# A change to a kernel

A Trainium2 kernel in Tile for eight cores. Each change is traced through the code before it is run; then its result is given, and at the end why.

## The inputs

From the reference program:

~~~python
D_MODEL = 1024
BATCH = 1
SEQ = 2048
DEPTH = 1
D_MIX = D_MODEL
A_HEADS = 4
A_HEAD_DIM = 128
A_WIDTH = A_HEADS * A_HEAD_DIM
CONV_K = 4
CHUNK = 64
B_Q_HEADS = 8
B_KV_HEADS = 2
B_HEAD_DIM = 64
B_GROUP = B_Q_HEADS // B_KV_HEADS
B_WIDTH = B_Q_HEADS * B_HEAD_DIM
B_KV_WIDTH = B_KV_HEADS * B_HEAD_DIM
WINDOW = 128
BLOCK = 128
IN_SIZES = (A_WIDTH, A_WIDTH, A_WIDTH, A_WIDTH, A_HEADS, A_HEADS,
            B_WIDTH, B_KV_WIDTH, B_KV_WIDTH, B_WIDTH)
IN_COLS = sum(IN_SIZES)
DEEPNORM_ALPHA = (2 * DEPTH) ** 0.25
DEEPNORM_BETA = (8 * DEPTH) ** -0.25
LN_EPS = 1e-5
RMS_EPS = 1e-6
L2_EPS = 1e-6
kernel_name = "hybrid_deltanet_swa_sink_alibi_deepnorm"
_drawn_inputs = setup_float32
def setup_float32(seed: int = 0) -> dict:
    key = jax.random.key(0)
    ks = jax.random.split(key, 10)
    x = jax.random.normal(ks[0], (BATCH, SEQ, D_MODEL), jnp.float32)
    col_scale = np.concatenate([
        np.ones(2 * A_WIDTH), np.full(A_WIDTH, DEEPNORM_BETA), np.ones(A_WIDTH + 2 * A_HEADS),
        np.ones(B_WIDTH + B_KV_WIDTH), np.full(B_KV_WIDTH, DEEPNORM_BETA), np.ones(B_WIDTH)]).astype(np.float32)
    w_in = jax.random.normal(ks[1], (DEPTH, D_MODEL, IN_COLS), jnp.float32) * (D_MODEL ** -0.5) * jnp.asarray(col_scale)
    conv_w = jax.random.normal(ks[2], (DEPTH, CONV_K, 3 * A_WIDTH), jnp.float32) * (CONV_K ** -0.5)
    a_log = jnp.log(jax.random.uniform(ks[3], (DEPTH, A_HEADS), jnp.float32, 1.0, 16.0))
    dt = jnp.exp(jax.random.uniform(ks[4], (DEPTH, A_HEADS), jnp.float32, math.log(1e-3), math.log(1e-1)))
    dt_bias = dt + jnp.log(-jnp.expm1(-dt))
    norm_w = 1.0 + 0.02 * jax.random.normal(ks[5], (DEPTH, A_HEAD_DIM), jnp.float32)
    sinks = 0.5 * jax.random.normal(ks[6], (DEPTH, B_Q_HEADS), jnp.float32)
    w_out = jax.random.normal(ks[7], (DEPTH, D_MIX, D_MODEL), jnp.float32) * (D_MIX ** -0.5) * DEEPNORM_BETA
    ln_g = 1.0 + 0.02 * jax.random.normal(ks[8], (DEPTH, D_MODEL), jnp.float32)
    ln_b = 0.02 * jax.random.normal(ks[9], (DEPTH, D_MODEL), jnp.float32)
    return {"x": x, "w_in": w_in, "conv_w": conv_w, "a_log": a_log, "dt_bias": dt_bias,
            "norm_w": norm_w, "sinks": sinks, "w_out": w_out, "ln_g": ln_g, "ln_b": ln_b}
def setup_float32(seed=0):
    import zlib
    import numpy as np
    out = dict(_drawn_inputs(seed))
    spreads = {}
    factors = {'norm_w': 23.83, 'sinks': 36.698, 'ln_g': 8.98, 'ln_b': 8.558}
    for name, (base, spread) in spreads.items():
        noise = np.random.default_rng([zlib.crc32(name.encode()), seed]).standard_normal(out[name].shape)
        drawn = base * np.exp(spread * noise) if base else spread * noise
        out[name] = __import__('jax').numpy.asarray(drawn.astype(out[name].dtype))
    for name, factor in factors.items():
        out[name] = (out[name] * factor).astype(out[name].dtype)
    return out
def setup_inputs():
    return {k: jnp.asarray(v).astype(jnp.bfloat16) for k, v in setup_float32(0).items()}
~~~

## The kernel

This version passes the check below.

~~~python
import contextlib
import numpy as np
import ml_dtypes
import concourse.bass as bass
import concourse.tile as tile
from concourse import mybir
from concourse.libnrt import PhysicalAddress
from concourse.replica_groups import get_dma_mask_from_physical, logical_to_physical_core_id
BF = mybir.dt.bfloat16
F32 = mybir.dt.float32
ACT = mybir.ActivationFunctionType
ALU = mybir.AluOpType
AX = mybir.AxisListType
PS = bass.MemoryType.PSUM
ALPHA = 2.0 ** 0.25
C_Q, C_K, C_V, C_ZA, C_B, C_QB, C_KB, C_VB, C_ZB, C_END = 0, 512, 1024, 1536, 2048, 2056, 2568, 2696, 2824, 3336
def input_shard_spec():
    return {}
def _tables():
    bf = ml_dtypes.bfloat16
    i = np.arange(128)
    lev = np.zeros((128, 5, 32), np.float32)
    s, c = (i % 32)[:, None], np.arange(32)[None, :]
    for n in range(5):
        b = 1 << n
        lev[:, n] = (s // (2 * b) == c // (2 * b)) & ((s // b) % 2 == 0) & ((c // b) % 2 == 1)
    q, k = i[:, None], i[None, :]
    big = -2.0 ** 30
    prev = np.where(k > q, -(q + 128.0 - k), big)
    cur = np.where(k <= q, -(q - k + 0.0), big)
    none = np.full((128, 128), big)
    dist = np.concatenate([np.concatenate([none, cur], 1), np.concatenate([prev, cur], 1)])
    return dict(lev=lev.astype(bf), dist=dist.astype(bf),
                flag=np.concatenate([np.zeros((128, 1)), np.ones((128, 1))]).astype(np.float32))
def kernel(tc, ins, outs):
    nc = tc.nc
    dram = {k: nc.inline_tensor(np.ascontiguousarray(v), name="tbl_" + k) for k, v in _tables().items()}
    x, w_in, conv_w = ins["x"], ins["w_in"], ins["conv_w"]
    out = outs[0]
    pid = nc.partition_id()
    PE, DVE, AC, PL, SP = nc.tensor, nc.vector, nc.scalar, nc.gpsimd, nc.sync
    with contextlib.ExitStack() as st:
        cst = st.enter_context(tc.tile_pool(name="cst", bufs=1))
        wk = st.enter_context(tc.tile_pool(name="wk", bufs=2))
        ps = st.enter_context(tc.tile_pool(name="ps", bufs=2, space=PS))
        pj = st.enter_context(tc.tile_pool(name="pj", bufs=4, space=PS))
        def P(tag, shape, name, dt=F32):
            if tag == "pj":
                return pj.tile(shape, dt, tag=tag, name=name)
            return ps.tile(shape, dt, tag=tag, name=name)
        def C(shape, name, dt=BF):
            return cst.tile(shape, dt, name=name)
        wo = C([128, 8, 1024], "wo")
        big = C([128, 4096], "big")
        w_sb = C([128, 8, C_END], "w_sb")
        wv = w_in[0].rearrange("(k p) c -> p k c", p=128)
        def wload(c0, c1):
            SP.dma_start(w_sb[:, :, c0:c1], wv[:, :, c0:c1])
        AC.dma_start(w_sb[:, 0:4, C_K:C_K + 256], wv[:, 0:4, C_K:C_K + 256])
        cw = C([48, 128], "cw")
        AC.dma_start(cw[:], conv_w[0].rearrange("j (t p) -> (j t) p", p=128))
        AC.preload_act_table_set("natural_log_exp_and_others")
        x_nat = C([128, 3, 1024], "x_nat")
        xr = x[0]
        for b in range(2):
            SP.dma_start(x_nat[:, 1 + b, :], xr[bass.ds(pid * 256 + 128 * b, 128), :])
        flag = C([128, 1], "flag", F32)
        SP.dma_start(flag[:], dram["flag"][bass.ds((pid > 0) * 128, 128), :])
        start = nc.s_assert_within((pid > 0) * (pid * 256 - 128), 0, 1664)
        SP.dma_start(x_nat[:, 0, :], xr[bass.ds(start, 128), :])
        SP.dma_start(w_sb[:, 4:8, C_K:C_K + 256], wv[:, 4:8, C_K:C_K + 256])
        w_ab = C([128, 8, 8], "w_ab")
        SP.dma_start(w_ab[:], wv[:, :, C_B:C_B + 8])
        def bcast(src, n, name, eng):
            t = C([128, n], name)
            eng.dma_start(t[:], src.partition_broadcast(128))
            return t
        alog = bcast(ins["a_log"][0], 4, "alog", AC)
        dtb = bcast(ins["dt_bias"][0], 4, "dtb", AC)
        sinks = bcast(ins["sinks"][0], 8, "sinks", AC)
        nw = C([128, 1], "nw")
        AC.dma_start(nw[:], ins["norm_w"][0].rearrange("(p o) -> p o", o=1))
        wload(C_K + 256, C_V)
        lev = C([128, 5, 32], "lev")
        SP.dma_start(lev[:], dram["lev"][:])
        dist = C([128, 2, 256], "dist")
        SP.dma_start(dist[:, 1], dram["dist"][128:256, :])
        SP.dma_start(dist[:, 0], dram["dist"][bass.ds((pid > 0) * 128, 128), :])
        for c0 in (C_V, C_V + 256):
            wload(c0, c0 + 256)
        wload(C_KB, C_ZB)
        wload(C_Q, C_Q + 512)
        wload(C_QB, C_KB)
        wload(C_ZB, C_END)
        wload(C_ZA, C_B)
        wov = ins["w_out"][0].rearrange("(t p) d -> p t d", p=128)
        SP.dma_start(wo[:, 4:8], wov[:, 4:8])
        lng = bcast(ins["ln_g"][0], 1024, "lng", SP)
        lnb = bcast(ins["ln_b"][0], 1024, "lnb", SP)
        st.enter_context(tc.manual_schedule(engines={mybir.EngineType.PE, mybir.EngineType.Activation}))
        zerob = C([128, 512], "zerob")
        PL.memset(zerob[:], 0.0)
        onesb = C([128, 128], "onesb")
        DVE.memset(onesb[:], 1.0)
        identb = C([128, 128], "identb")
        PL.affine_select(identb[:], onesb[:], [[1, 128]], ALU.is_equal, 0.0, base=0, channel_multiplier=-1)
        utri = C([128, 128], "utri")
        PL.affine_select(utri[:], onesb[:], [[1, 128]], ALU.is_ge, 0.0, base=0, channel_multiplier=-1)
        maskn = C([128, 128], "maskn", F32)
        PL.memset(maskn[:], 0.0)
        PL.affine_select(maskn[:], maskn[:], [[1, 128]], ALU.is_ge, -1e30, base=0, channel_multiplier=-1)
        meanb = C([128, 128], "meanb")
        DVE.memset(meanb[:], 1.0 / 128)
        eps = C([128, 3], "eps", F32)
        for j, v in enumerate((1e-6, 1e-5, 5.12e-10)):
            DVE.memset(eps[:, j:j + 1], v)
        Um = C([128, 8, 128], "Um")
        PL.memset(Um[:], 0.0)
        T64 = C([128, 8, 64], "T64")
        PL.memset(T64[:], 0.0)
        Ic = C([128, 32], "Ic")
        for q in range(4):
            qs = slice(32 * q, 32 * q + 32)
            PL.tensor_copy(Ic[qs], identb[qs, qs])
        vbb = C([128, 3, 2, 65], "vbb")
        PL.memset(vbb[:], 1.0)
        swap = C([128, 128], "swap")
        PL.tensor_copy(swap[:, 0:64], identb[:, 64:128])
        PL.tensor_copy(swap[:, 64:128], identb[:, 0:64])
        a_hi = float(np.float32(ml_dtypes.bfloat16(ALPHA)))
        aI = C([128, 2, 128], "aI")
        PL.tensor_scalar(aI[:, 0], identb[:], a_hi, None, ALU.mult)
        PL.tensor_scalar(aI[:, 1], identb[:], ALPHA - a_hi, None, ALU.mult)
        pwarm = P("pj", [128, 512], "pwarm")
        def warm(n):
            for _ in range(n):
                PE.matmul(pwarm[:], zerob[:, 0:128], zerob[:], start=True, stop=True)
        warm(7)
        pw = P("pj", [128, 48], "pw", BF)
        cwf = C([128, 48], "cwf", F32)
        diag_kv = wo[:, 0:4].rearrange("p t d -> p (t d)").rearrange("p (t j m) -> p t j m", t=8, j=4)
        diag_q = C([128, 4, 4, 128], "diag_q")
        def diag(t):
            return diag_q[:, t] if t < 4 else diag_kv[:, t - 4]
        def pool_diag(ts):
            for t in ts:
                for j in range(4):
                    PL.tensor_scalar(diag(t)[:, j], identb[:], cwf[:, 12 * j + t:12 * j + t + 1], None, ALU.mult)
        xT = C([128, 8, 384], "xT")
        for b in (1, 2, 0):
            for hf in range(2):
                pt = P(("dn", "po")[hf], [128, 4, 128], "pxt", BF)
                for k in range(4):
                    if k == 0 and b == 1:
                        warm(1)
                    PE.transpose(pt[:, k], x_nat[:, b, 512 * hf + 128 * k:512 * hf + 128 * k + 128], identb[:])
                if b == 1 and hf == 1:
                    PE.transpose(pw[:], cw[:], identb[0:48, 0:48])
                    DVE.tensor_copy(cwf[:], pw[:])
                dst = xT[:, 4 * hf:4 * hf + 4, 128 * b:128 * b + 128]
                if b == 0:
                    if hf:
                        DVE.tensor_scalar(dst, pt[:], flag[:, 0:1], None, ALU.mult)
                    else:
                        AC.activation(dst, pt[:], ACT.Copy, scale=flag[:, 0:1])
                elif hf:
                    DVE.tensor_copy(dst, pt[:])
                else:
                    AC.copy(dst, pt[:])
        for j in range(4):
            DVE.tensor_scalar(diag(4)[:, j], identb[:], cwf[:, 12 * j + 4:12 * j + 5], None, ALU.mult)
        pool_diag((8, 9, 10, 11))
        bias = C([128, 2, 2, 2, 2, 256], "bias")
        for b in range(2):
            for h in range(8):
                PL.tensor_scalar(bias[:, b, h // 4, h % 2, (h // 2) % 2], dist[:, b], 2.0 ** (-(h + 1)), None, ALU.mult)
        pool_diag((0, 1, 2, 3))
        nsink = C([128, 8], "nsink", F32)
        nwf = C([128, 1], "nwf", F32)
        qkvT = C([128, 12, 256], "qkvT")
        sq = C([128, 4, 256], "sq")
        pend = []
        def finish(t, acc):
            e = wk.tile([128, 256], F32, name="ez")
            AC.activation(e[:], acc, ACT.Tanh, scale=0.5)
            DVE.scalar_tensor_tensor(qkvT[:, t], e[:], 1.0, acc, ALU.add, ALU.mult)
            if 4 <= t < 8:
                DVE.tensor_tensor(sq[:, t - 4], qkvT[:, t], qkvT[:, t], ALU.mult)
        def conv(t, hT):
            pc = P("pj", [128, 256], "pc")
            for j in range(4):
                PE.matmul(pc[:], diag(t)[:, j], hT[:, j:j + 256], start=j == 0, stop=j == 3)
            finish(t, pc[:])
        def flush():
            while pend:
                conv(*pend.pop(0))
        def proj(t):
            ph = P("pj", [128, 259], "ph")
            for k in range(8):
                PE.matmul(ph[:], w_sb[:, k, 128 * t:128 * t + 128], xT[:, k, 125:384], start=k == 0, stop=k == 7)
            flush()
            hT = wk.tile([128, 260], BF, name="hT")
            (AC.copy if t in (1, 3, 4, 7) or t >= 8 else DVE.tensor_copy)(hT[:, 0:259], ph[:])
            pend.append((t, hT))
        kb = C([128, 384], "kb")
        kw = C([128, 384], "kw")
        qb = C([128, 4, 256], "qb")
        gz = C([128, 8, 256], "gz")
        def f_kb():
            pk = P("pj", [128, 384], "pkb")
            for k in range(8):
                PE.matmul(pk[:], w_sb[:, k, C_KB:C_VB], xT[:, k, :], start=k == 0, stop=k == 7)
            flush()
            DVE.tensor_copy(kb[:], pk[:])
        def f_vb():
            pv = P("pj", [128, 3, 128], "pvb")
            for b in range(3):
                for k in range(8):
                    PE.matmul(pv[:, b], xT[:, k, 128 * b:128 * b + 128], w_sb[:, k, C_VB:C_ZB], start=k == 0, stop=k == 7)
            DVE.tensor_scalar(vbb[:, :, :, 0:64], pv[:].rearrange("p b (k d) -> p b k d", k=2), 0.5, None, ALU.mult)
            pk = P("pj", [128, 384], "pkw")
            PE.matmul(pk[:], swap[:], kb[:], start=True, stop=True)
            AC.copy(kw[:], pk[:])
        def f_qb(i):
            pq = P("pj", [128, 256], "pqb")
            for k in range(8):
                PE.matmul(pq[:], w_sb[:, k, C_QB + 128 * i:C_QB + 128 * i + 128], xT[:, k, 128:384], start=k == 0, stop=k == 7)
            flush()
            AC.activation(qb[:, i], pq[:], ACT.Copy, scale=0.125)
        def f_z(t):
            pz = P("pj", [128, 256], "pzg")
            for k in range(8):
                c0 = C_ZA + 128 * t if t < 4 else C_ZB + 128 * (t - 4)
                PE.matmul(pz[:], w_sb[:, k, c0:c0 + 128], xT[:, k, 128:384], start=k == 0, stop=k == 7)
            flush()
            ez = wk.tile([128, 256], F32, name="ez")
            AC.activation(ez[:], pz[:], ACT.Tanh, scale=0.5)
            DVE.scalar_tensor_tensor(gz[:, t], ez[:], 1.0, pz[:], ALU.add, ALU.mult)
            if t < 4:
                PL.tensor_scalar(gz[:, t], gz[:, t], nwf[:, 0:1], None, ALU.mult)
        yT = C([128, 8, 256], "yT")
        swa = {}
        ytok = C([128, 2, 512], "ytok")
        later = []
        def D(key=None):
            for e in [e for e in later if key in (None, e[0])]:
                later.remove(e)
                e[1]()
        def f_s(b, kv):
            D()
            swa[b, kv] = [wk.tile([128, 4, 256], BF, name="Pn"), wk.tile([128, 4], F32, name="nm"), None]
            Pn, nm, _ = swa[b, kv]
            ss = [P("pj", [128, 2, 256], "s") for _ in range(2)]
            for g in range(2):
                PE.matmul(ss[g][:], identb[:], bias[:, b, kv, g], start=True, stop=False)
            for i2 in range(2):
                for g in range(2):
                    ks = kb if g == kv else kw
                    PE.matmul(ss[g][:, i2], qb[64 * g:64 * g + 64, 2 * kv + i2, 128 * b:128 * b + 128], ks[64 * g:64 * g + 64, 128 * b:128 * b + 256], start=False, stop=i2 == 1)
            for g in range(2):
                j = 2 * g
                mx = wk.tile([128, 2], F32, name="mx")
                DVE.tensor_reduce(mx[:], ss[g][:], AX.X, ALU.max)
                DVE.scalar_tensor_tensor(nm[:, j:j + 2], mx[:], -1.0, nsink[:, 4 * kv + j:4 * kv + j + 2], ALU.mult, ALU.min)
                for i2 in range(2):
                    later.append(((b, kv), lambda g=g, j=j, i2=i2: AC.activation(Pn[:, j + i2], ss[g][:, i2], ACT.Exp, bias=nm[:, j + i2:j + i2 + 1])))
        def f_t(b, kv):
            D((b, kv))
            Pn, nm, _ = swa[b, kv]
            pp = P("po" if b == 0 else "pj", [128, 2, 4, 128], "pp", BF)
            for kbk in range(2):
                for j in range(4):
                    PE.transpose(pp[:, kbk, j], Pn[:, j, 128 * kbk:128 * kbk + 128], identb[:])
            PT = wk.tile([128, 2, 4, 128], BF, name="PT")
            AC.copy(PT[:], pp[:])
            swa[b, kv][2] = PT
            DVE.tensor_tensor(nm[:], nm[:], nsink[:, 4 * kv:4 * kv + 4], ALU.subtract)
            AC.activation(nm[:], nm[:], ACT.Exp)
        def f_v(b, kv):
            Pn, nm, PT = swa[b, kv]
            pO = P("po" if b == 0 else "pj", [128, 4, 65], "pO")
            for j in range(4):
                for kbk in range(2):
                    PE.matmul(pO[:, j], PT[:, kbk, j], vbb[:, b + kbk, kv], start=kbk == 0, stop=kbk == 1)
            den = wk.tile([128, 4], F32, name="den")
            DVE.tensor_tensor(den[:], pO[:, :, 64], nm[:], ALU.add)
            DVE.reciprocal(den[:], den[:])
            DVE.tensor_tensor(ytok[:, b, 256 * kv:256 * kv + 256].rearrange("p (i g d) -> p g i d", i=2, g=2), pO[:, :, 0:64].rearrange("p (g i) d -> p g i d", g=2), den[:].rearrange("p (g i) -> p g i", g=2).unsqueeze(3).to_broadcast([128, 2, 2, 64]), ALU.mult)
        def f_y(b):
            py = P("po" if b == 0 else "dn", [128, 4, 128], "pyt", BF)
            for i in range(4):
                PE.transpose(py[:, i], ytok[:, b, 128 * i:128 * i + 128], identb[:])
            def fin_y():
                DVE.tensor_tensor(yT[:, 4:8, 128 * b:128 * b + 128], py[:], gz[:, 4:8, 128 * b:128 * b + 128], ALU.mult)
            if b:
                return fin_y
            fin_y()
        pys = {}
        def f_out(b, n, t):
            if t == 4:
                pys[b, n] = P("pj", [128, 512], "pyo")
            if t < 6:
                PE.matmul(pys[b, n][:], aI[:, t - 4], x_nat[:, 1 + b, 512 * n:512 * n + 512], start=t == 4, stop=False)
            else:
                t -= 2
                PE.matmul(pys[b, n][:], yT[:, t, 128 * b:128 * b + 128], wo[:, t, 512 * n:512 * n + 512], start=False, stop=False)
        def S(b, kv):
            return 1.1, lambda: f_s(b, kv)
        def Z(i):
            return 1.05, lambda: f_z(i)
        T = lambda b, kv: (0.55, lambda: f_t(b, kv))
        V = lambda b, kv: (0.3, lambda: f_v(b, kv))
        Q = lambda t: (1.5, lambda: proj(t))
        fills = [Q(t) for t in (8, 9, 10, 11)]
        fills += [(1.6, f_kb), (1.6, f_vb)]
        fills += [(1.05, lambda i=i: f_qb(i)) for i in range(4)]
        fills += [S(0, 0), Z(4), Z(5), Z(6), T(0, 0), S(0, 1), Z(7), V(0, 0), Q(0), T(0, 1), S(1, 0), Q(1), V(0, 1), Q(2), S(1, 1), T(1, 0), (0.3, lambda: f_y(0)), V(1, 0), Q(3), Z(0)]
        def F(t=1.0):
            while fills and t > 0:
                c, fn = fills.pop(0)
                fn()
                t -= c
        proj(4)
        pab = P("dn", [128, 2, 8], "pab")
        for c in range(2):
            for k in range(8):
                PE.matmul(pab[:, c], xT[:, k, 128 + 128 * c:256 + 128 * c], w_ab[:, k], start=k == 0, stop=k == 7)
        tt = C([128, 2, 8], "tt", F32)
        DVE.tensor_scalar(tt[:, :, 0:4], pab[:, :, 0:4], -1.0, None, ALU.mult)
        DVE.tensor_tensor(tt[:, :, 4:8], pab[:, :, 4:8], dtb[:].unsqueeze(1).to_broadcast([128, 2, 4]), ALU.add)
        pw2 = P("pj", [128, 48], "pw2", BF)
        PE.transpose(pw2[:], cw[:], identb[0:48, 0:48])
        cwf2 = C([128, 48], "cwf2", F32)
        DVE.tensor_copy(cwf2[:], pw2[:])
        def late_diag(t):
            for j in range(4):
                DVE.tensor_scalar(diag(t)[:, j], identb[:], cwf2[:, 12 * j + t:12 * j + t + 1], None, ALU.mult)
        late_diag(5)
        ab = C([128, 2, 8], "ab", F32)
        AC.activation(ab[:], tt[:], ACT.Abs)
        AC.activation(ab[:], ab[:], ACT.Exp, scale=-1.0)
        AC.activation(ab[:], ab[:], ACT.Ln, bias=1.0)
        sp = C([128, 2, 8], "sp", F32)
        DVE.scalar_tensor_tensor(sp[:], tt[:], 0.0, ab[:], ALU.max, ALU.add)
        ea = C([128, 4], "ea", F32)
        AC.activation(ea[:], alog[:], ACT.Exp)
        gg = C([128, 2, 4], "gg", F32)
        DVE.scalar_tensor_tensor(gg[:], sp[:, :, 4:8], -1.0, ea[:].unsqueeze(1).to_broadcast([128, 2, 4]), ALU.mult, ALU.mult)
        g3 = C([128, 2, 8], "g3")
        gr = C([128, 8], "gr", F32)
        ggf = gg[:].rearrange("p c h -> p (c h)")
        DVE.tensor_copy(g3[:, 0], ggf)
        DVE.tensor_tensor(gr[:], ggf, g3[:, 0], ALU.subtract)
        DVE.tensor_copy(g3[:, 1], gr[:])
        late_diag(6)
        proj(5)
        late_diag(7)
        proj(6)
        pG = P("dn", [128, 2, 8], "pG")
        for j in range(2):
            PE.matmul(pG[:, 0], utri[:], g3[:, j], start=j == 0, stop=j == 1)
        for j in range(2):
            PE.matmul(pG[:, 1], onesb[:], g3[:, j], start=j == 0, stop=j == 1)
        G = C([128, 2, 8], "G", F32)
        DVE.tensor_copy(G[:], pG[:])
        beta = C([128, 8], "beta", F32)
        AC.activation(beta[:].rearrange("p (c h) -> p c h", c=2), sp[:, :, 0:4], ACT.Exp, scale=-1.0)
        eGl = C([128, 8], "eGl", F32)
        DVE.tensor_tensor(eGl[:], G[:, 1], G[:, 0], ALU.subtract)
        AC.activation(eGl[:], eGl[:], ACT.Exp)
        neG = C([128, 8], "neG", F32)
        AC.activation(neG[:], G[:, 0], ACT.Exp)
        DVE.tensor_scalar(neG[:], neG[:], -1.0, None, ALU.mult)
        gt = C([128, 8], "gt", F32)
        AC.activation(gt[:], G[:, 1], ACT.Exp)
        AC.activation(nsink[:].rearrange("p (k g i) -> p k g i", k=2, g=2), sinks[:].rearrange("p (k i g) -> p k g i", k=2, i=2), ACT.Copy, scale=-1.0)
        AC.activation(nwf[:], nw[:], ACT.Copy, scale=0.5)
        gI = C([128, 8, 128], "gI")
        for u in range(8):
            PL.tensor_scalar(gI[:, u], identb[:], gt[:, u:u + 1], None, ALU.mult)
        Gm = big[:, 0:2048].bitcast(F32).rearrange("p (u t) -> p u t", u=8)
        qf = C([128, 8, 128], "qf")
        for hf in range(2):
            pb = P("po", [128, 4, 128], "pb")
            for i in range(4):
                for j in range(2):
                    PE.matmul(pb[:, i], g3[:, j, 4 * hf + i:4 * hf + i + 1].to_broadcast([128, 128]), utri[:], start=j == 0, stop=j == 1)
            us = slice(4 * hf, 4 * hf + 4)
            AC.activation(qf[:, us], pb[:], ACT.Exp)
            for i in range(4):
                u = 4 * hf + i
                DVE.scalar_tensor_tensor(Gm[:, u], pb[:, i], G[:, 0, u:u + 1], maskn[:], ALU.subtract, ALU.add)
        AT = big[:, 2048:3072].rearrange("p (u t) -> p u t", u=8)
        E = big[:, 3072:4096].rearrange("p (u t) -> p u t", u=8)
        proj(7)
        F(0.1)
        for hf in range(2):
            AC.activation(E[:, 4 * hf:4 * hf + 4], Gm[:, 4 * hf:4 * hf + 4], ACT.Exp)
        F(0.1)
        pss = P("dn", [128, 8], "pss")
        for h in range(4):
            for c in range(2):
                PE.matmul(pss[:, 4 * c + h:4 * c + h + 1], sq[:, h, 128 * c:128 * c + 128], onesb[:, 0:1], start=True, stop=True)
        f = C([128, 8], "f", F32)
        DVE.tensor_scalar(f[:], pss[:], 4e-6, None, ALU.add)
        ss = C([128, 8], "ss", F32)
        DVE.tensor_copy(ss[:], pss[:])
        DVE.reciprocal(f[:], f[:])
        DVE.tensor_tensor(f[:], f[:], beta[:], ALU.mult)
        kds = C([128, 8], "kds", F32)
        DVE.tensor_tensor(kds[:], f[:], eGl[:], ALU.mult)
        for hf in range(2):
            pk = P("po", [128, 4, 128], "pk")
            for h in range(4):
                kk = qkvT[:, 4 + h, 128 * hf:128 * hf + 128]
                PE.matmul(pk[:, h], kk, kk, start=True, stop=True)
            for h in range(4):
                u = 4 * hf + h
                if hf == 0:
                    DVE.scalar_tensor_tensor(AT[:, u], pk[:, h], f[:, u:u + 1], E[:, u], ALU.mult, ALU.mult)
                else:
                    AC.activation(AT[:, u], pk[:, h], ACT.Copy, scale=f[:, u:u + 1])
            if hf:
                DVE.tensor_tensor(AT[:, 4:8], AT[:, 4:8], E[:, 4:8], ALU.mult)
        ATd = C([128, 8, 32], "ATd")
        for q in range(4):
            qs = slice(32 * q, 32 * q + 32)
            DVE.tensor_copy(ATd[qs], AT[qs, :, qs])
        L = C([128, 5, 8, 32], "L")
        def mask(n):
            DVE.tensor_tensor(L[:, n], ATd[:], lev[:, n].unsqueeze(1).to_broadcast([128, 8, 32]), ALU.mult)
        mask(0)
        Uc = C([128, 8, 32], "Uc")
        Tc = C([128, 8, 32], "Tc")
        DVE.tensor_tensor(Uc[:], Ic[:].unsqueeze(1).to_broadcast([128, 8, 32]), L[:, 0], ALU.subtract)
        for n in range(1, 5):
            mask(n)
        F(4.0)
        def tiles(fn):
            for u in range(8):
                for q in range(4):
                    fn(u, slice(32 * q, 32 * q + 32))
        pT = P("dn", [128, 8, 32], "pT")
        tiles(lambda u, qs: PE.matmul(pT[qs, u], Uc[qs, u], Ic[qs], start=True, stop=True))
        AC.copy(Tc[:], pT[:])
        kd = C([128, 8, 128], "kd")
        R = C([128, 8, 256], "R")
        def kside(hf):
            pkt = P("po", [128, 4, 128], "pkt", BF)
            us = slice(4 * hf, 4 * hf + 4)
            for h in range(4):
                PE.transpose(pkt[:, h], qkvT[:, 4 + h, 128 * hf:128 * hf + 128], identb[:])
            for h in range(4):
                u = 4 * hf + h
                AC.activation(R[:, u, 128:256], pkt[:, h], ACT.Copy, scale=neG[:, u:u + 1])
            DVE.tensor_tensor(kd[:, us], pkt[:], kds[:, us].unsqueeze(2).to_broadcast([128, 4, 128]), ALU.mult)
        def vside(hf):
            pvt = P("po", [128, 4, 128], "pvt", BF)
            us = slice(4 * hf, 4 * hf + 4)
            for h in range(4):
                PE.transpose(pvt[:, h], qkvT[:, 8 + h, 128 * hf:128 * hf + 128], identb[:])
            DVE.tensor_tensor(R[:, us, 0:128], pvt[:], kn[:, us].unsqueeze(2).to_broadcast([128, 4, 128]), ALU.mult)
        QK = C([128, 8, 128], "QK")
        qdT = C([128, 8, 128], "qdT")
        def qside(hf):
            pq = P("po", [128, 4, 128], "pq")
            us = slice(4 * hf, 4 * hf + 4)
            for h in range(4):
                PE.matmul(pq[:, h], qkvT[:, 4 + h, 128 * hf:128 * hf + 128], qkvT[:, h, 128 * hf:128 * hf + 128], start=True, stop=True)
            DVE.tensor_tensor(QK[:, us], pq[:], E[:, us], ALU.mult)
            PL.tensor_tensor(qdT[:, us], qkvT[:, 0:4, 128 * hf:128 * hf + 128], qf[:, us], ALU.mult)
        kn = C([128, 8], "kn", F32)
        I32 = mybir.dt.int32
        hs = C([128, 8], "hs", F32)
        yr = C([128, 8], "yr", F32)
        ti = C([128, 8], "ti", F32)
        DVE.tensor_scalar(hs[:], ss[:], 0.25, 1e-6, ALU.mult, ALU.add)
        DVE.tensor_scalar(ti[:].bitcast(I32), hs[:].bitcast(I32), 1, None, ALU.arith_shift_right)
        DVE.tensor_scalar(yr[:].bitcast(I32), ti[:].bitcast(I32), -1, 0x5f3759df, ALU.mult, ALU.add)
        for _ in range(3):
            DVE.tensor_tensor(ti[:], yr[:], yr[:], ALU.mult)
            DVE.tensor_tensor(ti[:], ti[:], hs[:], ALU.mult)
            DVE.tensor_scalar(ti[:], ti[:], -0.5, 1.5, ALU.mult, ALU.add)
            DVE.tensor_tensor(yr[:], yr[:], ti[:], ALU.mult)
        DVE.tensor_tensor(kn[:], yr[:], hs[:], ALU.mult)
        Y = C([128, 8, 32], "Y")
        for n in range(1, 5):
            F(1.1)
            pY = P("dn", [128, 8, 32], "pY")
            tiles(lambda u, qs: PE.matmul(pY[qs, u], L[qs, n, u], Tc[qs, u], start=True, stop=True))
            AC.copy(Y[:], pY[:])
            D()
            F(1.1 if n != 2 else 1.2)
            D()
            if n == 2:
                kside(0)
                kside(1)
            pZ = P("dn", [128, 8, 32], "pZ")
            pZt = P("dn", [128, 8, 32], "pZt")
            tiles(lambda u, qs: PE.matmul(pZ[qs, u], Uc[qs, u], Y[qs, u], start=True, stop=True))
            tiles(lambda u, qs: PE.matmul(pZt[qs, u], Y[qs, u], Uc[qs, u], start=True, stop=True))
            DVE.tensor_tensor(Tc[:], Tc[:], pZ[:], ALU.subtract)
            DVE.tensor_tensor(Uc[:], Uc[:], pZt[:], ALU.subtract)
            if n == 4:
                for q in range(4):
                    qs = slice(32 * q, 32 * q + 32)
                    DVE.tensor_copy(Um[qs, :, qs], Uc[qs])
                DVE.tensor_copy(T64[0:32, :, 0:32], Tc[0:32])
                DVE.tensor_copy(T64[32:64, :, 32:64], Tc[32:64])
            if n == 3:
                vside(0)
            if n == 4:
                vside(1)
        F(1.1)
        pY = P("dn", [128, 8, 32], "pY5")
        for u in range(8):
            for q in (0, 2):
                a, b = slice(32 * q, 32 * q + 32), slice(32 * q + 32, 32 * q + 64)
                PE.matmul(pY[b, u], AT[a, u, b], Tc[a, u], start=True, stop=True)
        for q in (1, 3):
            qs = slice(32 * q, 32 * q + 32)
            AC.activation(Y[qs], pY[qs], ACT.Copy, scale=-1.0)
        D()
        F(1.1)
        pZ = P("dn", [128, 8, 32], "pZ5")
        pZt = P("dn", [128, 8, 32], "pZt5")
        for u in range(8):
            PE.matmul(pZ[32:64, u], Uc[32:64, u], Y[32:64, u], start=True, stop=True)
        for u in range(8):
            for q in (0, 2):
                a, b = slice(32 * q, 32 * q + 32), slice(32 * q + 32, 32 * q + 64)
                PE.matmul(pZt[a, u], Y[b, u], Uc[b, u], start=True, stop=True)
        DVE.tensor_copy(T64[32:64, :, 0:32], pZ[32:64])
        for q in (0, 2):
            a = slice(32 * q, 32 * q + 32)
            AC.copy(Um[a, :, 32 * q + 32:32 * q + 64], pZt[a])
        F(1.1)
        Y6 = C([128, 8, 64], "Y6")
        pY = P("dn", [128, 8, 64], "pY6")
        for u in range(8):
            PE.matmul(pY[64:128, u], AT[0:64, u, 64:128], T64[0:64, u], start=True, stop=True)
        AC.activation(Y6[64:128], pY[64:128], ACT.Copy, scale=-1.0)
        F(1.1)
        pZt = P("dn", [128, 8, 64], "pZt6")
        for u in range(8):
            PE.matmul(pZt[0:64, u], Y6[64:128, u], Um[64:128, u, 64:128], start=True, stop=True)
        AC.copy(Um[0:64, :, 64:128], pZt[0:64])
        F(0.8)
        SP.dma_start(wo[:, 0:4], wov[:, 0:4])
        for u in range(8):
            PL.tensor_scalar(E[:, u], E[:, u], f[:, u:u + 1], None, ALU.mult)
        uw = C([128, 8, 256], "uw")
        for i in range(4):
            pu = P(("dn", "po")[i % 2], [128, 2, 256], "pu")
            for j in range(2):
                PE.matmul(pu[:, j], Um[:, 2 * i + j], R[:, 2 * i + j], start=True, stop=True)
            if i % 2:
                DVE.tensor_copy(uw[:, 2 * i:2 * i + 2], pu[:])
            else:
                AC.copy(uw[:, 2 * i:2 * i + 2], pu[:])
        B1 = C([128, 4, 128], "B1")
        A1 = C([128, 4, 128], "A1")
        A2T = C([128, 4, 128], "A2T")
        pA = P("dn", [128, 4, 128], "pA")
        for h in range(4):
            PE.matmul(pA[:, h], kd[:, h], uw[:, h, 128:256], start=True, stop=False)
            PE.matmul(pA[:, h], identb[:], gI[:, h], start=False, stop=True)
        AC.copy(A1[:], pA[:])
        pA2 = P("dn", [128, 4, 128], "pA2")
        for h in range(4):
            PE.matmul(pA2[:, h], uw[:, 4 + h, 128:256], kd[:, 4 + h], start=True, stop=False)
            PE.matmul(pA2[:, h], identb[:], gI[:, 4 + h], start=False, stop=True)
        DVE.tensor_copy(A2T[:], pA2[:])
        pB = P("po", [128, 4, 128], "pB")
        for h in range(4):
            PE.matmul(pB[:, h], kd[:, h], uw[:, h, 0:128], start=True, stop=True)
        AC.copy(B1[:], pB[:])
        F(0.2)
        mine = C([128, 4, 2, 128], "mine")
        pAs = P("dn", [128, 4, 128], "pAs")
        pBs = P("dn", [128, 4, 128], "pBs")
        for h in range(4):
            PE.matmul(pAs[:, h], A1[:, h], A2T[:, h], start=True, stop=True)
        for h in range(4):
            PE.matmul(pBs[:, h], A2T[:, h], B1[:, h], start=True, stop=False)
            PE.matmul(pBs[:, h], kd[:, 4 + h], uw[:, 4 + h, 0:128], start=False, stop=True)
        DVE.tensor_copy(mine[:, :, 0], pAs[:])
        AC.copy(mine[:, :, 1], pBs[:])
        every = w_sb[:, :, 512:1536]
        with tc.collective(replica_groups=[list(range(8))], shared_outs=[every], sems=1) as cc:
            inc = cc.remote_dma_broadcast_einops(every, mine[:].rearrange("p h e d -> p (h e d)"), remote_sem=cc.sems[0], repeat="R p f -> S p R f")
            cc.wait_inc(cc.sems[0], inc, acquire=[every])
        D()
        F(99)
        flush()
        q2 = C([128, 4, 256], "q2")
        QpT = C([128, 2, 4, 128], "QpT")
        Q2T = C([128, 4, 128], "Q2T")
        def q_prime(c):
            pQ = P("dn", [128, 4, 128], "pQ")
            for h in range(4):
                PE.matmul(pQ[:, h], uw[:, 4 * c + h, 128:256], QK[:, 4 * c + h], start=True, stop=True)
            DVE.tensor_tensor(QpT[:, 0] if c == 0 else Q2T[:], pQ[:], qdT[:, 4 * c:4 * c + 4], ALU.add)
        f_z(1)
        qside(1)
        qside(0)
        f_t(1, 1)
        q_prime(1)
        f_z(2)
        q_prime(0)
        pQ = P("dn", [128, 4, 128], "pQ3")
        for h in range(4):
            PE.matmul(pQ[:, h], A1[:, h], Q2T[:, h], start=True, stop=True)
        AC.copy(QpT[:, 1], pQ[:])
        f_z(3)
        AC.preload_act_table_set("natural_log_exp_and_others")
        PL.tensor_scalar(q2[:], qkvT[:, 0:4], 0.016384, None, ALU.mult)
        PL.tensor_tensor(q2[:], q2[:], qkvT[:, 0:4], ALU.mult)
        po = []
        for c in range(2):
            p = P("po", [128, 4, 128], "poacc")
            PE.matmul(p[:], zerob[:, 0:128], zerob[:], start=True, stop=False)
            for h in range(4):
                PE.matmul(p[:, h], uw[:, 4 * c + h, 0:128], QK[:, 4 * c + h], start=False, stop=False)
                if c:
                    PE.matmul(p[:, h], B1[:, h], Q2T[:, h], start=False, stop=False)
            po.append(p)
        outs_b = [(b, n, t) for b in range(2) for ts in ((4, 5), range(6, 10)) for n in range(2) for t in ts]
        def part(k):
            for _ in range(k):
                if outs_b:
                    f_out(*outs_b.pop(0))
        S = big[:].rearrange("p (r h d) -> p r h d", r=8, h=4)
        PL.memset(S[:, 0], 0.0)
        ev = every.rearrange("p r (h e d) -> p r h e d", h=4, e=2)
        DVE.tensor_copy(S[:, 1], ev[:, 0, :, 1])
        for r in range(1, 7):
            pa = P("dn", [128, 2, 128], "pSa")
            for h in range(2):
                PE.matmul(pa[:, h], ev[:, r, h, 0], S[:, r, h], start=True, stop=True)
            DVE.tensor_tensor(S[:, r + 1, 0:2], pa[:], ev[:, r, 0:2, 1], ALU.add)
            pb = P("dn", [128, 2, 128], "pSb")
            if r == 1:
                f_v(1, 1)
            else:
                part(1)
            for h in range(2):
                PE.matmul(pb[:, h], ev[:, r, 2 + h, 0], S[:, r, 2 + h], start=True, stop=False)
                PE.matmul(pb[:, h], identb[:], ev[:, r, 2 + h, 1], start=False, stop=True)
            AC.copy(S[:, r + 1, 2:4], pb[:])
            if r == 1:
                part(1)
        part(2)
        st.enter_context(tc.manual_schedule(engines={mybir.EngineType.DVE}))
        Sin = C([128, 4, 128], "Sin")
        DVE.tensor_copy(Sin[:].rearrange("p h d -> p (h d)").unsqueeze(1), S.rearrange("p r h d -> p r (h d)")[:, bass.ds(pid, 1)])
        f_y(1)()
        fin = C([128, 2, 1024], "fin")
        pr = {}
        def o_in(b):
            for h in range(4):
                PE.matmul(po[b][:, h], Sin[:, h], QpT[:, b, h], start=False, stop=h == 3)
        def o_sq(b):
            osq = wk.tile([128, 4, 128], BF, name="osq")
            AC.activation(osq[:], po[b][:], ACT.Square)
            og = wk.tile([128, 4, 128], BF, name="og")
            DVE.tensor_tensor(og[:], po[b][:], gz[:, 0:4, 128 * b:128 * b + 128], ALU.mult)
            pr[b] = P("dn", [128, 4, 128], "pr")
            PE.matmul(pr[b][:], meanb[:], q2[:, :, 128 * b:128 * b + 128], start=True, stop=False)
            return osq, og
        def o_rms(b, osq, og, parts=1):
            lr = wk.tile([128, 4, 128], F32, name="lr")
            rs = wk.tile([128, 4, 128], BF, name="rs")
            todo = []
            w = 4 // parts
            for i in range(parts):
                hs_ = slice(w * i, w * i + w)
                AC.activation(lr[:, hs_], pr[b][:, hs_], ACT.Ln, bias=eps[:, 2:3])
                AC.activation(rs[:, hs_], lr[:, hs_], ACT.Exp, scale=-0.5)
                todo.append(lambda hs_=hs_: DVE.tensor_tensor(yT[:, hs_, 128 * b:128 * b + 128], og[:, hs_], rs[:, hs_], ALU.mult))
            return lambda: [fn() for fn in todo]
        st6, rs2 = {}, {}
        def y_mm(b, n, ts=range(4)):
            for t in ts:
                PE.matmul(pys[b, n][:], yT[:, t, 128 * b:128 * b + 128], wo[:, t, 512 * n:512 * n + 512], start=False, stop=t == 3)
        def y_sum(b, n):
            if n == 0:
                st6[b] = wk.tile([128, 2, 6], F32, name="st6")
            DVE.bn_stats(st6[b][:, n], pys[b, n][:])
        def y_stat(b, early):
            mv = wk.tile([128, 2], F32, name="mv")
            DVE.bn_aggr(mv[:], st6[b][:])
            rstd = wk.tile([128, 1], F32, name="rstd")
            AC.activation(rstd[:], mv[:, 1:2], ACT.Ln, bias=eps[:, 1:2])
            AC.activation(rstd[:], rstd[:], ACT.Exp, scale=-0.5)
            nb = wk.tile([128, 2], F32, name="nb")
            DVE.tensor_scalar(nb[:, 0:1], mv[:, 0:1], -1.0, None, ALU.mult)
            tt0 = None
            if early:
                tt0 = wk.tile([128, 512], F32, name="tt0")
                DVE.scalar_tensor_tensor(tt0[:], pys[b, 0][:], nb[:, 0:1], lng[:, 0:512], ALU.add, ALU.mult)
            AC.activation(nb[:, 1:2], rstd[:], ACT.Copy, scale=nb[:, 0:1])
            if early:
                early()
            return tt0, rstd, nb
        def y_fin(b, tt0, rstd, nb):
            for n in ((1,) if tt0 is not None else (0, 1)):
                ns = slice(512 * n, 512 * n + 512)
                xn = wk.tile([128, 512], BF, name="xn")
                AC.activation(xn[:], pys[b, n][:], ACT.Identity, bias=nb[:, 1:2], scale=rstd[:, 0:1])
                if tt0 is not None:
                    DVE.scalar_tensor_tensor(fin[:, b, 0:512], tt0[:], rstd[:, 0:1], lnb[:, 0:512], ALU.mult, ALU.add)
                DVE.tensor_tensor(xn[:], xn[:], lng[:, ns], ALU.mult)
                DVE.tensor_tensor(fin[:, b, ns], xn[:], lnb[:, ns], ALU.add)
        o_in(0)
        s0 = o_sq(0)
        part(2)
        PE.matmul(pr[0][:], meanb[:], s0[0][:], start=False, stop=True)
        o_rms(0, *s0, parts=2)()
        o_in(1)
        s1 = o_sq(1)
        while len(outs_b) > 12:
            part(1)
        part(2)
        y_mm(0, 0, (0, 1))
        y_mm(0, 1, (0, 1))
        y_mm(0, 0, (2, 3))
        y_sum(0, 0)
        PE.matmul(pr[1][:], meanb[:], s1[0][:], start=False, stop=True)
        fin1 = o_rms(1, *s1)
        y_mm(0, 1, (2, 3))
        y_sum(0, 1)
        part(99)
        a0 = y_stat(0, fin1)
        y_mm(1, 0)
        y_mm(1, 1)
        y_fin(0, *a0)
        y_sum(1, 0)
        y_sum(1, 1)
        a1 = y_stat(1, False)
        y_fin(1, *a1)
        gath = w_sb[:, :, 1288:3336]
        ov = out[0].rearrange("(r b p) d -> b p r d", b=2, p=128)
        pieces = [(0, 0, 256), (0, 256, 512), (0, 512, 768), (0, 768, 1024), (1, 0, 256), (1, 256, 512), (1, 512, 768), (1, 768, 1024)]
        with tc.collective(replica_groups=[list(range(8))], shared_outs=[gath], sems=8) as cc:
            for arm in tc.SwitchCoreId([mybir.EngineType.Pool, mybir.EngineType.SP], n=256):
                rank = arm.logical % 8
                cores = [PhysicalAddress.from_phys(logical_to_physical_core_id(arm.logical - rank + r, arm.node_id_4), node_id=arm.node_id_4) for r in range(8)]
                masks = [get_dma_mask_from_physical(c.phys, cores[0].phys) for c in cores]
                if rank == 0:
                    cc.wait_entry_barrier(synchronizes=[gath])
                    SP.dma_start(ov[0][:, 0], fin[:, 0])
                for n, (b, c0, c1) in enumerate(pieces):
                    bs = slice(1024 * b + c0, 1024 * b + c1)
                    if rank:
                        cc.remote_dma(gath[:, rank, bs], fin[:, b, c0:c1], remote_sem=cc.sems[n], pid=cores[0].pnc, routing_id=cores[0].rid, dma_engine_mask=masks[rank])
                    else:
                        if n == 4:
                            SP.dma_start(ov[1][:, 0], fin[:, 1])
                        cc.wait_inc(cc.sems[n], sum(m.bit_count() for m in masks[1:]), acquire=[gath[:, 1:8, bs]])
                        SP.dma_start(ov[b][:, 1:8, c0:c1], gath[:, 1:8, bs])
~~~

## The check

Each version is built for the chip and then run in the instruction-level simulator with its race detector on. The run must end, and the outputs must be finite and agree with the reference within bounds. A version can fail by a data race, a semaphore race, a deadlock, NaN or inf, wrong values, a read of memory that it has not written, or a refusal by the build. The simulator fills memory that was never written with NaN and refuses most reads of bytes that still belong to an earlier tile. Tile gives a tile its slot at its first write; tiles of one tag take their slots in the order in which the code first writes them, while other ready work may be reordered; a deadlock over slots is found when the kernel is built.

## Change 1, to the kernel above

~~~diff
--- before.py
+++ after.py
@@ -636,8 +636,9 @@
         DVE.tensor_copy(S[:, 1], ev[:, 0, :, 1])
         for r in range(1, 7):
             pa = P("dn", [128, 2, 128], "pSa")
+            s_in = (lambda h: S[:, r, h]) if r > 1 else (lambda h: ev[:, 0, h, 1])
             for h in range(2):
-                PE.matmul(pa[:, h], ev[:, r, h, 0], S[:, r, h], start=True, stop=True)
+                PE.matmul(pa[:, h], ev[:, r, h, 0], s_in(h), start=True, stop=True)
             DVE.tensor_tensor(S[:, r + 1, 0:2], pa[:], ev[:, r, 0:2, 1], ALU.add)
             pb = P("dn", [128, 2, 128], "pSb")
             if r == 1:
@@ -645,7 +646,7 @@
             else:
                 part(1)
             for h in range(2):
-                PE.matmul(pb[:, h], ev[:, r, 2 + h, 0], S[:, r, 2 + h], start=True, stop=False)
+                PE.matmul(pb[:, h], ev[:, r, 2 + h, 0], s_in(2 + h), start=True, stop=False)
                 PE.matmul(pb[:, h], identb[:], ev[:, r, 2 + h, 1], start=False, stop=True)
             AC.copy(S[:, r + 1, 2:4], pb[:])
             if r == 1:
@@ -662,7 +663,11 @@
                 PE.matmul(po[b][:, h], Sin[:, h], QpT[:, b, h], start=False, stop=h == 3)
         def o_sq(b):
             osq = wk.tile([128, 4, 128], BF, name="osq")
-            AC.activation(osq[:], po[b][:], ACT.Square)
+            if b:
+                AC.activation(osq[:], po[b][:], ACT.Square)
+            else:
+                for hs_ in (slice(0, 2), slice(2, 4)):
+                    AC.activation(osq[:, hs_], po[b][:, hs_], ACT.Square)
             og = wk.tile([128, 4, 128], BF, name="og")
             DVE.tensor_tensor(og[:], po[b][:], gz[:, 0:4, 128 * b:128 * b + 128], ALU.mult)
             pr[b] = P("dn", [128, 4, 128], "pr")
@@ -700,8 +705,6 @@
                 tt0 = wk.tile([128, 512], F32, name="tt0")
                 DVE.scalar_tensor_tensor(tt0[:], pys[b, 0][:], nb[:, 0:1], lng[:, 0:512], ALU.add, ALU.mult)
             AC.activation(nb[:, 1:2], rstd[:], ACT.Copy, scale=nb[:, 0:1])
-            if early:
-                early()
             return tt0, rstd, nb
         def y_fin(b, tt0, rstd, nb):
             for n in ((1,) if tt0 is not None else (0, 1)):
@@ -710,12 +713,15 @@
                 AC.activation(xn[:], pys[b, n][:], ACT.Identity, bias=nb[:, 1:2], scale=rstd[:, 0:1])
                 if tt0 is not None:
                     DVE.scalar_tensor_tensor(fin[:, b, 0:512], tt0[:], rstd[:, 0:1], lnb[:, 0:512], ALU.mult, ALU.add)
+                    if b == 0:
+                        fin1()
                 DVE.tensor_tensor(xn[:], xn[:], lng[:, ns], ALU.mult)
                 DVE.tensor_tensor(fin[:, b, ns], xn[:], lnb[:, ns], ALU.add)
         o_in(0)
         s0 = o_sq(0)
-        part(2)
-        PE.matmul(pr[0][:], meanb[:], s0[0][:], start=False, stop=True)
+        part(1)
+        for hs_ in (slice(0, 2), slice(2, 4)):
+            PE.matmul(pr[0][:, hs_], meanb[:], s0[0][:, hs_], start=False, stop=hs_.start == 2)
         o_rms(0, *s0, parts=2)()
         o_in(1)
         s1 = o_sq(1)
@@ -726,18 +732,18 @@
         y_mm(0, 1, (0, 1))
         y_mm(0, 0, (2, 3))
         y_sum(0, 0)
+        y_mm(0, 1, (2, 3))
         PE.matmul(pr[1][:], meanb[:], s1[0][:], start=False, stop=True)
-        fin1 = o_rms(1, *s1)
-        y_mm(0, 1, (2, 3))
         y_sum(0, 1)
         part(99)
-        a0 = y_stat(0, fin1)
+        a0 = y_stat(0, True)
+        fin1 = o_rms(1, *s1)
+        y_fin(0, *a0)
         y_mm(1, 0)
         y_mm(1, 1)
-        y_fin(0, *a0)
         y_sum(1, 0)
         y_sum(1, 1)
-        a1 = y_stat(1, False)
+        a1 = y_stat(1, True)
         y_fin(1, *a1)
         gath = w_sb[:, :, 1288:3336]
         ov = out[0].rearrange("(r b p) d -> b p r d", b=2, p=128)
~~~

### Trace

Step 1. Hunks in order.
- Scan loop: adds lambda `s_in`. At r = 1 the moving operand of both matmul groups becomes `ev[:, 0, h, 1]` (a view of `w_sb`) instead of `S[:, 1, h]` (a view of `big`). PSUM tiles `pSa` and `pSb`, tag "dn".
- `o_sq`: for b = 0 the Square becomes two halves, heads 0:2 and 2:4, of `po[0]` into `osq`.
- `y_stat`: the call `early()` goes; `early` is now a flag.
- `y_fin`: for b = 0, `fin1()` is called after the first `fin` write.
- Tail: `part(2)` becomes `part(1)`. The closing matmul of `pr[0]` becomes two matmuls of 256 columns.
- Tail: `y_mm(0, 1, (2, 3))` moves before the `pr[1]` matmul, `o_rms(1)` moves after `y_stat(0, True)`, `y_fin(0)` moves before `y_mm(1, *)`, and batch 1 takes the `tt0` path.

Step 2. Scan, r = 1. Is `ev[:, 0, h, 1]` the value that was read before? `DVE.tensor_copy(S[:, 1], ev[:, 0, :, 1])` is a bf16 to bf16 copy, so the bits agree. The shape is [128, 128] with unit step, in SBUF, legal as a moving operand. The lambda closes over `ev` and takes `h`; at r = 2 and r = 6 the other lambda reads `S[:, r, h]` with the current r, since each lambda is used within its own trip. S block 2 is written at r = 1 (heads 0:2 by the DVE add, 2:4 by `AC.copy`) before r = 2 reads it.

Step 3. Who writes those bytes? The broadcast fills `every = w_sb[:, :, 512:1536]`, and `cc.wait_inc(cc.sems[0], inc, acquire=[every])` covers rank 0 as well as the others. The neighbouring operand `ev[:, 1, h, 0]` comes through the same acquire. The matmul loses its wait on the DVE copy, but no longer reads that copy's output. `S[:, 1]` remains written, for the `bass.ds(pid, 1)` read into `Sin`.

Step 4. Does the later collective overwrite a byte being read? `gath` is columns 1288:3336 and overlaps `every` at 1288:1536, which is part of head 3. `ev[:, 0, 3, 1]` is columns 1408:1536 of row block 0. Remote writes go to `gath[:, rank, bs]` only under `if rank:`, so row block 0 receives none. Local reads of 1288:1536 are also inside `shared_outs=[gath]`. No new overlap results.

Step 5. `o_sq(0)` halves. Both write disjoint halves of `osq` and read `po[0]` after `o_in(0)` has closed it. `og` reads the same bank on DVE: can ACT and DVE collide? The PSUM page of the Trainium skill makes even two reads in one bank and quadrant a collision. Tile serializes any two engines' accesses to one bank within a tensor, so each half is ordered against the DVE read.

Step 6. `pr[0]` accumulation. `PE.matmul(pr[b][:], meanb[:], q2..., start=True, stop=False)` covers all 512 columns, clearing and setting the bits. The two halves use start=False and so add, per the skill's accumulate rule; neither clears the other's columns. The first half carries stop=False, the second stop=True. Does heads 0:2 never carrying stop=True matter? Per the PSUM page, `last_mm` behaves as 0x0, so the sum is unaffected; `o_in` likewise stops only at h == 3 and `po[b][:]` is then read whole. The Ln of half 0 is issued after both matmuls, and the bank-level dependency orders it after PE's second write.

Step 7. Counting `outs_b`. It holds 2 × (4 + 8) = 24 entries. The scan takes 6 (one each trip), then `part(2)` makes 8. Now `part(1)` makes 9, leaving 15; the `while len(outs_b) > 12` loop takes 3 instead of 2. All 12 batch-0 entries still precede `y_mm(0, ...)`. The following `part(2)` opens `pys[1, 0]`, and `part(99)` issues the remaining 10. The four `pys` tiles take the four "pj" slots in the same order as before.

Step 8. Moved definitions. `fin1 = o_rms(1, *s1)` is assigned before `y_fin(0, *a0)` calls it, and `y_fin` reads it from the enclosing scope at call time. `y_stat(0, True)` returns a non-None `tt0`, so the loop is `(1,)` and `fin1()` runs once. It writes `yT[:, 0:4, 128:256]`; `y_mm(1, 0)` and `y_mm(1, 1)` are issued after it, so the true dependency is recorded. For b = 1 the test `if b == 0` skips it. With `early()` removed, `True` is never called.

Step 9. Queue orders, all three engines being fixed. PE: `y_mm(0,1,(2,3))`, the `pr[1]` matmul, `part(99)`, `y_mm(1,*)`. ACT: Ln, Exp, Copy for `nb`, then Ln, Exp on `pr[1]`, then Identity. DVE: `bn_aggr`, `nb`, `tt0`, `fin` for columns 0:512, the `fin1` multiply, then the two on `xn`. Can they wait in a ring? `fin1` needs `rs`, which needs `pr[1]`, whose matmul needs `osq` from an earlier Square. Every edge points backwards in emission order, so a ring could come only from slots.

Step 10. Slots. Tag "dn": `pyt`, `pr[0]`, `pr[1]` over two; `pr[1]` needs `pyt` released by `fin_y`, which DVE issues before. `lr`, `rs`, `mv`, `nb`, `rstd`, `tt0` each get two tiles over `bufs=2`, so no tile waits on a predecessor. `xn` falls from three tiles to two. `tt0` for batch 1 is no growth.

Step 11. Batch 1 through `tt0`. (y + (−mean))·g in F32, then ·rstd + b into `fin[:, 1, 0:512]`, and n = 1 covers 512:1024: the same formula as batch 0, with one PSUM input per DVE instruction. `fin[:, 1]` is complete before the collective's reads are traced. `rstd` is ready, written by ACT before.

Step 12. Weighing. No step left a fault standing. The riskiest new accesses are the direct read of `ev[:, 0, h, 1]`, closed by `acquire=[every]`, and the half-width accumulation into `pr[0]`, closed by the full-bank start=True matmul. The remaining doubt is how the builder treats the orders seen only in part. The forecast is that the version passes.

Verdict before the run: it passes the check (chance of passing: 91 in 100).

### Result

The version passed the check.

## Why change 1 passed

A near version read memory that it had not written, or went out of bounds:

~~~text
concourse.bass_interp.WorkerFailure: Worker process crashed during simulation: 1 (exit code 1), 2 (exit code 1), 3 (exit code 1), 4 (exit code 1), 5 (exit code 1), 6 (exit code 1), 7 (exit code 1), 8 (exit code 1)
Worker 1 raised RuntimeError: Attempt to read data for sbuf tensor yT_325 (id: 46) accessed memory that's uninitialized
(The other workers' errors are in this exception's `raised`, and on stderr.)
~~~

From that version to this one:

~~~diff
--- before.py
+++ after.py
@@ -739,7 +739,7 @@
         a0 = y_stat(0, True)
         fin1 = o_rms(1, *s1)
+        y_fin(0, *a0)
         y_mm(1, 0)
         y_mm(1, 1)
-        y_fin(0, *a0)
         y_sum(1, 0)
         y_sum(1, 1)
~~~

The change could most easily have broken in the tail. The first half of `yT` for batch 1, `yT[:, 0:4, 128:256]`, is written only by the multiply in `fin1`. The change moves that call out of `y_stat` and into `y_fin`, under `if b == 0:`. The readers are `y_mm(1, 0)` and `y_mm(1, 1)`, which take `yT[:, t, 128 * b:128 * b + 128]` for t = 0 to 3.

What keeps it right is `y_fin(0, *a0)` standing before both calls. The write is then traced first, and Tile records the read after it.

The near version differs only in that line's place: `y_fin(0, *a0)` came after `y_mm(1, 1)`. PE then read the four blocks with no earlier write for Tile to order against. The message says `sbuf tensor yT_325` was read while "uninitialized". The reader is likely `y_mm(1, 0)`, since the message names no instruction.

Before change 1 the same order held through `early()` inside `y_stat(0, fin1)`, which preceded `y_mm(1, 0)`.

The rule, writer before reader in the code, comes from Tile's tracing of accesses and the simulator's check on unwritten bytes.

On a chip. No chip run of this version is shown, and a pass in the simulator leaves that open.

The trace in hindsight. The forecast was right. Step 8 decided it: `fin1` runs once, from `y_fin(0, *a0)`, and `y_mm(1, 0)` and `y_mm(1, 1)` are "issued after it". 

Step 12 names the `ev` read and the `pr[0]` halves as the riskiest accesses; the near run shows the `yT` order was the tighter one, though step 8 had already closed it. Step 12's doubt about builder order is settled for this build and simulator only. No step rests on left-out lines.

To carry over. When a deferred write such as `fin1` moves to another call site in Tile, find every reader of its bytes and check that the new call is traced before the first of them.
